# A change to a kernel

A Trainium2 kernel in raw Bass. Each change is traced through the code before it is run; then its result is given, and at the end why.

## The inputs

From the reference program:

~~~python
D_MODEL = 1024
BATCH = 1
SEQ = 256
DEPTH = 2
HEAD_DIM = 64
DIFF_HEADS = 4
DIFF_VDIM = 2 * HEAD_DIM
SB_HEADS = 8
DIFF_WIDTH = DIFF_HEADS * DIFF_VDIM
SB_WIDTH = SB_HEADS * HEAD_DIM
MIX_WIDTH = DIFF_WIDTH + SB_WIDTH
DIFF_QK = DIFF_HEADS * 2 * HEAD_DIM
SB_QK = SB_HEADS * HEAD_DIM
IN_WIDTH = 2 * DIFF_QK + DIFF_WIDTH + 2 * SB_QK + SB_WIDTH
Q_BLOCK = 128
PEER_HEADS = 8
N_KEYS = 128
N_EXPERTS = N_KEYS * N_KEYS
PEER_TOPK = 16
HALF_Q = 128
QUERY_DIM = 2 * HALF_Q
TOKEN_CHUNK = 128
DEEPNORM_ALPHA = (2.0 * DEPTH) ** 0.25
DEEPNORM_BETA = (8.0 * DEPTH) ** -0.25
LN_EPS = 1e-5
RMS_EPS = 1e-5
DH = 64
QBLK = 128
NSA_HEADS = 8
NSA_GROUPS = 2
NSA_R = NSA_HEADS // NSA_GROUPS
L_CMP = 32
D_CMP = 16
CMP_HIDDEN = 128
L_SLC = 64
N_SEL = 8
WINDOW = 512
MLA_HEADS = 4
MLA_NOPE = 64
MLA_ROPE = 32
MLA_V = 64
MLA_Q_LORA = 384
MLA_KV_LORA = 128
ROPE_THETA = 10000.0
FOX_HEADS = 4
XA_HEADS = 4
MEM_LEN = 256
D_FF = 4 * D_MODEL
T5_BUCKETS = 32
T5_MAX_DIST = 128
NEG = -1e30
def setup_inputs(seed=0):
    out = dict(first_inputs(seed))
    for name, value in second_inputs(seed + 1).items():
        if name != "x":
            out[name + "_2"] = value
    return out
def setup_inputs(seed=0):
    import zlib
    import numpy as np
    out = dict(_drawn_inputs(seed))
    spreads = {}
    factors = {'lam_q2': 3.022,
     'subln_g': 4.596,
     'cmp_pe_2': 7.113,
     'mla_q_norm_2': 8.0,
     'mla_kv_norm_2': 8.0}
    for name, (base, spread) in spreads.items():
        noise = np.random.default_rng([zlib.crc32(name.encode()), seed]).standard_normal(out[name].shape)
        drawn = base * np.exp(spread * noise) if base else spread * noise
        out[name] = __import__('jax').numpy.asarray(drawn.astype(out[name].dtype))
    for name, factor in factors.items():
        out[name] = (out[name] * factor).astype(out[name].dtype)
    return out
~~~

## The kernel

This version passes the check below. Parts that the changes do not touch are left out, as marked.

~~~python
import itertools
import math
from contextlib import ExitStack
import numpy as np
import concourse.bass as bass
from concourse import mybir
F32 = mybir.dt.float32
F32R = mybir.dt.float32r
U32 = mybir.dt.uint32
ALU = mybir.AluOpType
ACT = mybir.ActivationFunctionType
AX = mybir.AxisListType
P = 128
SEQ, D = 256, 1024
TT = SEQ // P
# ... lines 16 to 21 left out
HD = 64
A_SMALL = 0
A_PROJ = 1
A_WO = A_PROJ + 12
A_LN1 = A_WO + 4
# ... lines 27 to 60 left out
CONST = {}
_at = 0
for _name, _n in [("ident", P), ("flip", P), ("tri", P), ("ones", P), ("iota", P), ("alibi", 4 * 256), ("causal", 256),
                  ("strict", 384), ("negstrict", 384), ("cum", 256), ("rope", 64), ("cmpok", 30), ("bucket", 384),
                  ("eps", 3)]:
    CONST[_name] = slice(_at, _at + _n)
    _at += _n
CONST_COLS = _at
N_CMP = 15
A_LAM, A_SUBG, A_LINI, A_LOUT = 0, 256, 257, 258
# ... lines 71 to 76 left out
class Steps:
    def __init__(self, eng, sem, start, per_layer, layer):
        self.eng, self.sem, self.n = eng, sem, 0
        self.start, self.per_layer, self.layer = start, per_layer, layer
    def after(self, ins):
        self.n += 1
        ins.then_inc(self.sem, 1)
# ... lines 84 to 90 stand in the diff
        def sb(name, shape, dt=F32):
            return ctx.enter_context(nc.sbuf_tensor(name, shape, dt))
        def sem(name):
            return ctx.enter_context(nc.semaphore(name))
        x = sb("x", [P, TT, D])
        xT = sb("xT", [P, KC, SEQ])
        cs = sb("cs", [P, CONST_COLS])
# ... lines 98 to 111 left out
        ps = [ctx.enter_context(nc.psum_tensor(f"ps{i}", [P, 512], F32)) for i in range(8)]
        ident, tri, ones, iota = (cs[:, CONST[n]] for n in ("ident", "tri", "ones", "iota"))
# ... lines 114 to 116 left out
        def part(name, *shape, dt=F32R):
# ... lines 118 to 120 left out
        tile_h = part("tile_h", 2, TILE)
        x_h, x_l = part("x_h", KC, SEQ), part("x_l", KC, SEQ)
# ... lines 123 to 125 left out
        w_hl = [part("w_even", 2, 512), part("w_odd", 2, 512)]
        over[0] = hot_at
        hot_b, hot_m, hot_a = [], [], []
        for b in range(2):
            hots = part(f"hots{b}", (P + 4 * HALF) * 4, dt=F32).bitcast(BF16)
# ... lines 131 to 135 left out
        def room(n, start=None):
            if start is not None:
                at[0] = start
            at[0] += n
            assert at[0] <= ARENA
            return arena[:, at[0] - n:at[0]]
        def slot(k):
            return ring[:, k % SLOTS, :]
        def low_of(k):
            return ring_l[:, k % SLOTS, :]
        def chunks(k):
            return slot(k).rearrange("p (c n) -> p c n", c=KC)
        slot_full = [sem(f"slot_full{s}") for s in range(SLOTS)]
        tile_done = sem("tile_done")
        small_read = sem("small_read")
        loaded = sem("loaded")
        ln_var, ln_std, ln_x = sem("ln_var"), sem("ln_std"), sem("ln_x")
        xt_mm, xt_ready = sem("xt_mm"), sem("xt_ready")
        dve_step = sem("dve_step")
        stored = sem("stored")
        PA, PB = A_TILES // SLOTS, B_TILES // SLOTS
        def arrived(eng, block, l, k, i=0):
            base = l * PA if block == 1 else l * PB + LAYERS * PA
            eng.wait_ge(slot_full[k % SLOTS], (base + i + (k // SLOTS + 1)) * 16)
        def finished(eng, block, l, k, i=0):
            base = l * A_TILES if block == 1 else l * B_TILES + LAYERS * A_TILES
            eng.wait_ge(tile_done, base + 4 * i + (k + 1))
# ... lines 163 to 175 left out
        def up_tokens(w, src, bank, n=256):
# ... lines 177 to 181 left out
        def down(w, lhs, first, last_tile):
            for j in range(2):
                for tt in range(TT):
                    for half in range(2):
                        last = nc.tensor.matmul(ps[2 * tt + half][:, :], lhs(j, tt),
                                                w[:, j * D + half * 512:j * D + half * 512 + 512],
                                                start=(first and j == 0), stop=(last_tile and j == 1))
            return last
        def pe_turn_x(pe, n=None, tiles=1):
            for tt in range(TT):
                if n is not None:
                    pe.wait_ge(ln_x, n * TT + (tt + 1))
                if n is not None and tt == TT - 1:
                    pe.sem_inc(tile_done, tiles)
# ... lines 196 to 201 left out
        def act_turn_x(act, m):
            for tt in range(TT):
                for g in range(2):
                    act.wait_ge(xt_mm, m * 4 + (2 * tt + g + 1))
                    nc.scalar.activation(xT[:, 4 * g:4 * g + 4, tt * P:(tt + 1) * P],
                                         ps[4 + 2 * tt + g][:, :].rearrange("p (j n) -> p j n", j=4),
                                         ACT.Copy).then_inc(xt_ready, 1)
        def act_norm(act, n):
            act.wait_ge(ln_var, n + 1)
            nc.scalar.activation(std[:, :], mv[:, :, 1], ACT.Sqrt,
                                 bias=cs[:, CONST["eps"]][:, 0:1]).then_inc(ln_std, 1)
# ... lines 213 to 244 left out
        sc_first = sem("sc_first")
        sc_mm, sm_max, sm_exp, sm_p = sem("sc_mm"), sem("sm_max"), sem("sm_exp"), sem("sm_p")
        pt_mm, pt_ev, pv_mm = sem("pt_mm"), sem("pt_ev"), sem("pv_mm")
# ... lines 248 to 281 left out
        def act_units(act, base, units, fill_out=None):
            def exps(u):
# ... lines 284 to 287 left out
                for m in range(2):
                    last = nc.scalar.activation(E[:, u % 2, m, 0:klen], S[:, u % 2, m, 0:klen], ACT.Exp,
                                                bias=negmax[:, u % 2, m:m + 1], accum_out=total[:, u % 2, m:m + 1])
                last.then_inc(sm_exp, 1)
            exps(0)
            for u in range(len(units)):
# ... lines 294 to 301 left out
                nc.scalar.activation(PT[:, u % 2, 0:maps, 0:n, :],
                                     ps[6][:, :].rearrange("p (m k q) -> p m k q", m=2, k=2)[:, 0:maps, 0:n, :],
                                     ACT.Copy).then_inc(pt_ev, 1)
        def dve_units(dve, step, base, units, scale_probs):
            def bias(u):
# ... lines 307 to 315 left out
                elif w["minus"] is None:
                    for m in range(2):
                        last = nc.vector.scalar_tensor_tensor(s[:, m, :], raw[:, m, :], w["scale"], w["table"][m],
                                                              ALU.mult, ALU.add)
                else:
                    for m in range(2):
                        last = nc.vector.scalar_tensor_tensor(s[:, m, :], raw[:, m, :], w["minus"][m], w["table"][m],
                                                              ALU.subtract, ALU.add)
                step.after(last)
                nc.vector.tensor_reduce(negmax[:, u % 2, :], s, AX.X, ALU.max, negate=True).then_inc(sm_max, 1)
            bias(0)
            for u in range(len(units)):
                if u + 1 < len(units):
                    bias(u + 1)
# ... lines 330 to 332 left out
        def plain_scale(unit, u, step):
            klen = unit["keys"]
            if unit["gate"] is not None:
                step.after(nc.vector.tensor_tensor(rsum[:, u % 2, :], rsum[:, u % 2, :], unit["gate"], ALU.mult))
            for m in range(2):
                e = E[:, u % 2, m, 0:klen]
                last = nc.vector.tensor_scalar(e, e, rsum[:, u % 2, m:m + 1], None, ALU.mult)
            return last
        negmax, total, rsum = sb("negmax", [P, 2, 2]), sb("total", [P, 2, 2]), sb("rsum", [P, 2, 2])
        qk = room(16 * SEQ, 0).rearrange("p (b n) -> p b n", b=16)
        vt = room(TT * 1024).rearrange("p (t n) -> p t n", t=TT)
        S = room(1024).rearrange("p (u m k) -> p u m k", u=2, m=2)
        E = room(1024).rearrange("p (u m k) -> p u m k", u=2, m=2)
        PT = room(1024).rearrange("p (u m k q) -> p u m k q", u=2, m=2, k=2)
        shared_top = at[0]
# ... lines 348 to 354 stand in the diff
        elam = room(2)
        q2 = room(16 * SEQ, 0).rearrange("p (b n) -> p b n", b=16)
        sc = room(TT * 16 * P).rearrange("p (t h n) -> p t h n", t=TT, h=16)
        sc2 = room(4 * P).rearrange("p (h n) -> p h n", h=4)
        top = room(TT * 256).rearrange("p (t h n) -> p t h n", t=TT, h=16)
        topi = room(TT * 256).bitcast(U32).rearrange("p (t h n) -> p t h n", t=TT, h=16)
# ... lines 361 to 369 left out
        gexp = room(TT * P).rearrange("p (t h n) -> p t h n", t=TT, h=8)
        gsum = room(8)
        left = room(TT * P).rearrange("p (t n) -> p t n", t=TT)
        assert at[0] <= GATES
        keys = room(TILE, GATES + BLK * 512)
        proj_ev = sem("proj_ev")
# ... lines 376 to 384 stand in the diff
        hot_ready, hot_mm, gate_ev = sem("hot_ready"), sem("hot_mm"), sem("gate_ev")
        u_act, u_prod, wh_ready, u_w = sem("u_act"), sem("u_prod"), sem("wh_ready"), sem("u_w")
        hi_ready, lo_ready, xh_ready, xl_ready = sem("hi_ready"), sem("lo_ready"), sem("xh_ready"), sem("xl_ready")
        hot_rows = sem("hot_rows")
        alibi = cs[:, CONST["alibi"]].rearrange("p (h k) -> p h k", h=4)
        diff_units = []
        for qt in range(TT):
            for h in range(4):
                off = 0 if qt else P
                t = alibi[:, h, off:256]
                diff_units.append(dict(keys=P * (qt + 1), qt=qt, h=h, table=[t, t], scale=1.0, minus=None, gate=None,
                                       turned=1))
        def diff_scores(w, m, out):
            part = slice(64 * m, 64 * m + 64)
            return nc.tensor.matmul(out, qk[part, w["h"], w["qt"] * P:(w["qt"] + 1) * P],
                                    qk[part, 4 + w["h"], 0:w["keys"]], start=True, stop=True)
        def diff_values(w, m, pt):
# ... lines 402 to 404 left out
            for kt in range(n):
                diff_values.last = nc.tensor.matmul(ps[w["qt"]][:, w["h"] * P:(w["h"] + 1) * P], pt[:, kt, :],
                                                    vt[:, kt, w["h"] * P:(w["h"] + 1) * P],
                                                    start=(kt == 0), stop=(kt == n - 1))
            return diff_values.last
        def diff_scale(unit, u, step):
            klen = unit["keys"]
            e = E[:, u % 2, :, 0:klen]
            nc.vector.tensor_scalar(e[:, 0, :], e[:, 0, :], rsum[:, u % 2, 0:1], None, ALU.mult)
            step.after(nc.vector.tensor_tensor(rsum[:, u % 2, 1:2], rsum[:, u % 2, 1:2], neglam, ALU.mult))
            return nc.vector.scalar_tensor_tensor(e[:, 0, :], e[:, 1, :], rsum[:, u % 2, 1:2], e[:, 0, :],
                                                  ALU.mult, ALU.add)
        def tile_chunks(t):
            return t.rearrange("p (c n) -> p c n", c=KC)
        def pe_up(pe, k, s, g, i, j, between=None):
# ... lines 420 to 431 left out
            ins.then_inc(tile_done, 1)
# ... lines 433 to 437 left out
        def pe_down_block(pe, k, s, g, first, last):
            def add(i, j, opens=False, closes=False):
# ... lines 440 to 453 left out
                ins.then_inc(tile_done, 1)
# ... lines 455 to 463 left out
        def act_high(act, block, l, k, i, j):
            arrived(act, block, l, k + j, i)
            finished(act, block, l, k + j - 2, i)
            for hf in range(2):
                n = slice(1024 * hf, 1024 * hf + 1024)
                nc.scalar.activation(tile_h[:, j % 2, n], slot(k + j)[:, n], ACT.Copy).then_inc(hi_ready, 1)
# ... lines 470 to 473 left out
        def act_up_block(act, block, l, k, func, between=None):
            def part(i, first):
# ... lines 476 to 485 left out
        def act_down_block(act, block, l, k, g, func, between=None):
            def part(i, first):
                for j in range(4):
# ... lines 489 to 492 left out
                    nc.scalar.activation(w_hl[j % 2][:, 0, :], hbuf[:, bass.ds(4 * i + j, 1), :].rearrange("p o n -> p (o n)"),
                                         ACT.Copy).then_inc(wh_ready, 1)
                    if first and j == 0:
                        act_apply(act, block, l, k - BLK, BLK // 4 - 1, 3, func)
            part(0, True)
            with act.Fori(1, BLK // 4) as i:
                part(i, False)
        def dve_low(dve, k, s, i, j):
            for hf in range(2):
                n = slice(1024 * hf, 1024 * hf + 1024)
                dve.wait_ge(hi_ready, 2 * s + 8 * i + (2 * j + hf + 1))
                nc.vector.tensor_tensor(low_of(k + j)[:, n], slot(k + j)[:, n], tile_h[:, j % 2, n].bitcast(F32),
# ... lines 505 to 511 left out
        def dve_down_block(dve, k, s, g, factor, gates_built=None):
            with dve.Fori(0, BLK // 4) as i:
                if gates_built is not None:
                    dve.wait_ge(gate_ev, gates_built + 2)
                for j in range(4):
# ... lines 517 to 519 left out
                    nc.vector.tensor_tensor(h2, h2, factor(h2, i, j), ALU.mult).then_inc(u_prod, 1)
# ... lines 521 to 524 left out
        def act_split_x(act, n):
            nc.scalar.activation(x_h[:, :, :], xT[:, :, :], ACT.Copy).then_inc(xh_ready, 1)
# ... lines 527 to 532 left out
        def pe_block1(pe, l):
            pe.wait_ge(small_read, l + 1)
            pe.sem_inc(tile_done, 1)
            pe.wait_ge(xt_ready, l * 8 + 4)
            for j in range(6):
                k = A_PROJ + j
                arrived(pe, 1, l, k)
                if j >= 4:
                    pe.wait_ge(proj_ev, l * 12 + (j - 3))
                (up_features if j < 4 else up_tokens)(chunks(k), xT, 4 + j % 4).then_inc(tile_done, 1)
            pe.wait_ge(proj_ev, l * 12 + 6)
            def proj_piece(u, part):
                at = 12 * u + 6 * part
                for n, m in (divmod(a, 16) for a in range(at, at + 6)):
                    k = A_PROJ + 6 + n
                    if m == 0:
                        arrived(pe, 1, l, k)
                        if n >= 3:
                            pe.wait_ge(proj_ev, l * 12 + 6 + (n - 2))
                    last = up_piece("features" if n < 4 else "tokens", chunks(k), xT, (7, 2, 3)[n % 3], m, m + 1)
                    if m == 15:
                        last.then_inc(tile_done, 1)
            pe_units(pe, l * UNITS_A, diff_units, diff_scores, diff_values, proj_piece)
            pe.wait_ge(pt_ev, l * UNITS_A + UNITS_A)
            pe.wait_ge(proj_ev, l * 12 + 12)
# ... lines 558 to 600 stand in the diff
            pe.wait_ge(keys_ready, l + 1)
            pe.sem_inc(tile_done, 1)
            def key_scores(h):
                pe.wait_ge(wq_ev, l * 8 + (h + 1))
                if h >= 2:
                    pe.wait_ge(key_ev, l * 8 + (h - 1))
                for tt in range(TT):
# ... lines 608 to 613 left out
            for h in range(8):
                arrived(pe, 1, l, A_WQ + h)
                if h >= 2:
                    pe.wait_ge(wq_ev, l * 8 + (h - 1))
                up_features(chunks(A_WQ + h), xT, 4 + h % 2).then_inc(tile_done, 1)
# ... lines 619 to 623 left out
            def plain_up(i, j):
                k = A_EXP + j
                arrived(pe, 1, l, k, i)
                pe.wait_ge(u_act, g + 4 * i + (j + 1))
                up_features(chunks(k), xT, 4 + j % 2).then_inc(tile_done, 1)
# ... lines 629 to 633 left out
            for tt in range(TT):
                pe.wait_ge(chosen_ready, l * TT + (tt + 1))
                for c in range(3):
                    last = nc.tensor.transpose(ps[tt][:, c * P:(c + 1) * P], chosen[:, tt, c, :], ident)
# ... lines 638 to 648 left out
            for j in range(EARLY, BLK):
                arrived(pe, 1, l, A_EXP + j)
# ... lines 651 to 658 left out
                last.then_inc(tile_done, 1)
# ... lines 660 to 671 left out
        def act_block1(act, l):
            act.wait_ge(lam_sum, l + 1)
            nc.scalar.activation(elam, lamp, ACT.Exp).then_inc(lam_exp, 1)
            def proj_out(j, bank):
                finished(act, 1, l, A_PROJ + j)
                src = ps[bank][:, :].rearrange("p (a n) -> p a n", a=2)
                n = j % 6
                if n < 4:
                    to = 8 * (j // 6) + 2 * n
                    scale = HD ** -0.5 if n < 2 else 1.0
                    nc.scalar.activation(qk[:, to:to + 2, :], src, ACT.Copy, scale=scale).then_inc(proj_ev, 1)
                else:
                    c = 512 * (j // 6) + (n - 4) * 256
                    nc.scalar.activation(vt[:, :, c:c + 256], src, ACT.Copy).then_inc(proj_ev, 1)
            for j in range(6):
                proj_out(j, 4 + j % 4)
            def proj_done(u):
                for n in range(6):
                    if (16 * n + 15) // 12 == u - 1:
                        proj_out(6 + n, (7, 2, 3)[n % 3])
            act_units(act, l * UNITS_A, diff_units, proj_done)
            proj_done(UNITS_A)
# ... lines 694 to 724 stand in the diff
            def queries_out(h):
                finished(act, 1, l, A_WQ + h)
                nc.scalar.activation(q2[:, 2 * h:2 * h + 2, :], ps[4 + h % 2][:, :].rearrange("p (a n) -> p a n", a=2),
                                     ACT.Copy).then_inc(wq_ev, 1)
            queries_out(0)
            for h in range(8):
# ... lines 731 to 733 left out
                nc.scalar.activation(sc[:, :, 2 * h:2 * h + 2, :],
                                     ps[6 + h % 2][:, :].rearrange("p (t s n) -> p t s n", t=TT, s=2),
                                     ACT.Copy).then_inc(key_ev, 1)
# ... lines 737 to 740 left out
            for tt in range(TT):
                act.wait_ge(g_diff, l * TT + (tt + 1))
                nc.scalar.activation(gexp[:, tt, :, :], gexp[:, tt, :, :], ACT.Exp).then_inc(g_exp, 1)
            for j in range(EARLY - 8):
                act_apply(act, 1, l, A_EXP, 2, j, ACT.Gelu)
            for tt in range(TT):
                act.wait_ge(sel_mm, l * TT + (tt + 1))
                nc.scalar.activation(selT[:, 0:3, tt * P:(tt + 1) * P, :],
                                     ps[tt][:, 0:3 * P].rearrange("p (s t) -> p s t", s=3).unsqueeze(3)
                                     .to_broadcast([P, 3, P, 2]), ACT.Copy).then_inc(sel_ev, 1)
            def gate_out(base, n, at, b):
                act.wait_ge(hot_mm, base + n + (b + 3))
                nc.scalar.activation(arena[:, bass.ds(at, 512)], ps[6 + b][:, :], ACT.Copy).then_inc(gate_ev, 1)
# ... lines 754 to 773 left out
        def dve_block1(dve, l):
            step = Steps(dve, dve_step, 0, DVE_A, l)
            arrived(dve, 1, l, A_SMALL)
            small = slot(A_SMALL)
            lq = small[:, 0:256].rearrange("p (a b n) -> p a b n", a=2, b=2)
            nc.vector.tensor_copy(smA[:, 0:4], small[:, A_SUBG:A_SUBG + 4])
            step.after(nc.vector.tensor_tensor(lam2.rearrange("p (a n) -> p a n", a=2), lq[:, :, 0, :], lq[:, :, 1, :],
                                               ALU.mult))
            dve.sem_inc(small_read, 1)
            nc.vector.tensor_reduce(lamp, lam2.rearrange("p (a n) -> p a n", a=2), AX.X, ALU.add).then_inc(lam_sum, 1)
            step.after(nc.vector.tensor_scalar(smA[:, 0:1], smA[:, 0:1], smA[:, 2:3], None, ALU.mult))
            dve.wait_ge(lam_exp, l + 1)
# ... lines 786 to 812 stand in the diff
                rows = [(tt, 2 * h + s) for tt in range(TT) for s in range(2)]
                carry_wait()
                for tt, r in rows:
                    last = nc.vector.max(top[:, tt, r, 0:8], sc[:, tt, r, :])
                step.after(last)
                carry_wait()
# ... lines 819 to 829 left out
                for tt in range(TT):
                    t2 = top[:, tt, 2 * h:2 * h + 2, :]
                    last = nc.vector.tensor_tensor(cand[:, tt, :].rearrange("p (a b) -> p a b", a=16),
                                                   t2[:, 0, :].unsqueeze(2).to_broadcast([P, 16, 16]),
                                                   t2[:, 1, :].unsqueeze(1).to_broadcast([P, 16, 16]), ALU.add)
# ... lines 835 to 851 left out
            for tt in range(TT):
                nc.vector.tensor_copy(topf[:, tt, :, :], topi[:, tt, :, :])
                nc.vector.tensor_tensor(gexp[:, tt, :, :], best[:, tt, :, :],
                                        best[:, tt, :, 0:1].to_broadcast([P, 8, 16]), ALU.subtract).then_inc(g_diff, 1)
            dve.wait_ge(g_diff, l * TT + TT)
            for tt in range(TT):
# ... lines 858 to 861 left out
                for s in range(2):
                    for h in range(8):
                        last = nc.vector.tensor_tensor(hot[:, h, :, :],
                                                       half_f[:, s, h, :].unsqueeze(2).to_broadcast([P, 16, 16]),
                                                       iota[:, 0:16].unsqueeze(1).to_broadcast([P, 16, 16]), ALU.is_equal)
                    step.after(last)
                    for h in range(8):
                        last = nc.vector.tensor_tensor(hot[:, h, :, :], hot[:, h, :, :],
                                                       f2[:, h, s, :].unsqueeze(1).to_broadcast([P, 16, 16]), ALU.mult)
                    step.after(last)
                    step.after(nc.vector.tensor_reduce(chosen[:, tt, s, :].rearrange("p (h n) -> p h n", h=8), hot,
                                                       AX.X, ALU.add))
# ... lines 874 to 876 left out
                nc.vector.tensor_tensor(chosen[:, tt, 2, :].rearrange("p (h n) -> p h n", h=8), gexp[:, tt, :, :],
                                        gsum.unsqueeze(2).to_broadcast([P, 8, 16]), ALU.mult).then_inc(chosen_ready, 1)
# ... lines 879 to 976 left out
        b_ev, b_rms, b_root, b_scaled, c_mm, c_ev = (
            sem(n) for n in ("b_ev", "b_rms", "b_root", "b_scaled", "c_mm", "c_ev"))
        q_mm, kv_mm, kv_ev, mla_ready, mt_mm, mt_ev = (
            sem(n) for n in ("q_mm", "kv_mm", "kv_ev", "mla_ready", "mt_mm", "mt_ev"))
        xb_ready, hid_act, kc_mm, kc_ev = sem("xb_ready"), sem("hid_act"), sem("kc_mm"), sem("kc_ev")
        f_y, f_log, f_ready, f_mm, f_cum = (sem(n) for n in ("f_y", "f_log", "f_ready", "f_mm", "f_cum"))
        g_sig, cs_mm, cs_max, cs_exp, cs_p, ct_mm, ct_ev = (
            sem(n) for n in ("g_sig", "cs_mm", "cs_max", "cs_exp", "cs_p", "ct_mm", "ct_ev"))
        ob_ev, sig_ready, br_used, fill_ev = (sem(n) for n in ("ob_ev", "sig_ready", "br_used", "fill_ev"))
        x_ev, xo_ev = sem("x_ev"), sem("xo_ev")
        t_mm, t_ev, t_out, t_in, t_flip, t_ready = (
            sem(n) for n in ("t_mm", "t_ev", "t_out", "t_in", "t_flip", "t_ready"))
# ... lines 989 to 1005 left out
        for pair in range(4):
# ... lines 1007 to 1011 left out
        for pair in range(2):
            for qt in range(TT):
                mix_units.append(unit("mla", pair, qt, scale=96 ** -0.5))
        for pair in range(2):
# ... lines 1016 to 1019 left out
        def b_scores(w, m, out):
            kind, pair, qt = w["kind"], w["pair"], w["qt"]
            q = slice(qt * P, (qt + 1) * P)
            part = slice(64 * m, 64 * m + 64)
# ... lines 1024 to 1037 left out
        def b_values(w, m, pt):
            kind, pair, qt = w["kind"], w["pair"], w["qt"]
            part = slice(64 * m, 64 * m + 64)
            col = qt * P
            h = 2 * pair + m
            if kind in (1, 2):
                bank, v = pair, (lambda kt: vsw[:, kt, (kind - 1) * P + (pair // 2) * HD:][:, 0:HD])
            elif kind == "mla":
                bank, col, v = pair, col + SEQ, (lambda kt: mv2[:, kt, h, :])
            elif kind == "fox":
                bank, col, v = 2 + pair, col + SEQ, (lambda kt: fv[:, kt, h * HD:(h + 1) * HD])
            else:
                bank, v = pair, (lambda kt: xv[:, kt, h * HD:(h + 1) * HD])
# ... lines 1051 to 1060 left out
        def pe_block2(pe, l):
            turns = 4 + 8 * LAYERS + 12 * l
            pe.wait_ge(small_read, LAYERS + l + 1)
            pe.sem_inc(tile_done, 1)
            pe.wait_ge(xt_ready, turns)
            for j in range(12):
# ... lines 1067 to 1072 left out
                up.then_inc(tile_done, 1)
            pe.wait_ge(b_ev, l * 12 + 12)
            pe.wait_ge(xb_ready, l + 1)
            for j in range(2):
                arrived(pe, 2, l, B_CMP + j)
                w = slot(B_CMP + j).rearrange("p (l n) -> p l n", l=16)
                for s in range(2):
                    part = slice(64 * s, 64 * s + 64)
# ... lines 1081 to 1084 left out
                last.then_inc(tile_done, 1)
# ... lines 1086 to 1113 left out
            for tt in range(TT):
                for h in range(8):
                    part = slice(64 * (h % 2), 64 * (h % 2) + 64)
# ... lines 1117 to 1136 left out
            def gate_piece(u, part):
# ... lines 1138 to 1143 left out
                if m == 12:
                    last.then_inc(tile_done, 1)
            pe_units(pe, done_b + l * UNITS_B, mix_units, b_scores, b_values, gate_piece)
            pe.wait_ge(ob_ev, l * 4 + 4)
            for i in range(4):
# ... lines 1149 to 1159 left out
                last.then_inc(tile_done, 1)
            pe.wait_ge(br_used, l * 4 + 4)
            for j in range(4):
                arrived(pe, 2, l, B_MIX + j)
                down(slot(B_MIX + j), lambda i, tt: merged[:, 2 * j + i, tt * P:(tt + 1) * P], j == 0,
                     j == 3).then_inc(tile_done, 1)
# ... lines 1166 to 1169 left out
            up_features(chunks(B_XQ), xT, 4).then_inc(tile_done, 1)
# ... lines 1171 to 1174 left out
            up_tokens(chunks(B_XV), chunks(B_MEM), 6).then_inc(tile_done, 3)
# ... lines 1176 to 1179 left out
            down(slot(B_XO), lambda i, tt: xo[:, i, tt * P:(tt + 1) * P], True, True).then_inc(tile_done, 1)
# ... lines 1181 to 1188 left out
        def act_block2(act, l):
# ... lines 1190 to 1205 left out
            nc.scalar.activation(fa, fy, ACT.Abs).then_inc(f_log, 1)
            act.wait_ge(f_log, l * 3 + 1)
            nc.scalar.activation(fe, fa, ACT.Exp, scale=-1.0).then_inc(f_log, 1)
            act.wait_ge(f_log, l * 3 + 2)
            nc.scalar.activation(fl, fe, ACT.Ln, bias=1.0).then_inc(f_log, 1)
# ... lines 1211 to 1215 left out
            nc.scalar.activation(kcT[:, 0:2 * N_CMP], ps[6][:, 0:2 * N_CMP], ACT.Copy).then_inc(kc_ev, 1)
            nc.scalar.activation(vc[0:N_CMP, :], ps[7][0:N_CMP, 0:P], ACT.Copy).then_inc(kc_ev, 1)
            for tt in range(TT):
# ... lines 1219 to 1221 left out
                nc.scalar.activation(mv2[:, tt, :, :], kv[:, :, HD:2 * HD], ACT.Copy).then_inc(kv_ev, 1)
            for tt in range(TT):
                act.wait_ge(cs_max, l * 2 + (tt + 1))
                s = cS[:, tt, :, 0:CN[tt]]
                nc.scalar.activation(s, s, ACT.Exp).then_inc(cs_exp, 1)
# ... lines 1227 to 1232 left out
            for tt in range(TT):
                for g in range(2):
                    act.wait_ge(ct_mm, l * 4 + (2 * tt + g + 1))
                    nc.scalar.activation(PcT[0:CN[tt], tt, 4 * g:4 * g + 4, :],
                                         ps[4 + 2 * tt + g][0:CN[tt], :].rearrange("p (h q) -> p h q", h=4),
                                         ACT.Copy).then_inc(ct_ev, 1)
            def gate_out(u):
                if u >= 2 and u % 2 == 0:
                    n = u // 2 - 1
                    finished(act, 2, l, B_GATE + n)
                    nc.scalar.activation(sig[:, n // 3, n % 3, :], ps[7][:, :], ACT.Copy).then_inc(fill_ev, 1)
# ... lines 1244 to 1246 left out
            for b in range(4):
                nc.scalar.activation(oT[:, 2 * b:2 * b + 2, :], ps[b][:, :].rearrange("p (a n) -> p a n", a=2),
                                     ACT.Copy).then_inc(ob_ev, 1)
# ... lines 1250 to 1255 left out
            nc.scalar.activation(xq, ps[4][:, :].rearrange("p (a n) -> p a n", a=2), ACT.Copy,
                                 scale=HD ** -0.5).then_inc(x_ev, 1)
            finished(act, 2, l, B_XV)
            nc.scalar.activation(xk, ps[5][:, :].rearrange("p (a n) -> p a n", a=2), ACT.Copy).then_inc(x_ev, 1)
            nc.scalar.activation(xv, ps[6][:, :].rearrange("p (a n) -> p a n", a=2), ACT.Copy).then_inc(x_ev, 1)
            act_units(act, done_b + l * UNITS_B + len(mix_units), mem_units)
            act.wait_ge(pv_mm, done_b + (l + 1) * UNITS_B)
            for b in range(2):
                nc.scalar.activation(xo[:, b, :], ps[b][:, 0:SEQ], ACT.Copy).then_inc(xo_ev, 1)
# ... lines 1265 to 1270 left out
        def dve_block2(dve, l):
# ... lines 1272 to 1285 left out
            nc.vector.tensor_reduce(rms[:, :, 1], sq[:, :, 384:512], AX.X, ALU.add).then_inc(b_rms, 1)
# ... lines 1287 to 1302 left out
            for tt in range(TT):
                dve.wait_ge(c_mm, l * 2 + (tt + 1))
                nc.vector.tensor_tensor(cT[:, :, tt * P:(tt + 1) * P], ps[tt][:, :].rearrange("p (c q) -> p c q", c=4),
                                        smg.unsqueeze(2).to_broadcast([P, 4, P]), ALU.mult).then_inc(c_ev, 1)
# ... lines 1307 to 1333 left out
            for tt in range(TT):
                n = CN[tt]
                first = 31 if tt else 159
# ... lines 1337 to 1358 left out
            for i in range(4):
# ... lines 1360 to 1365 left out
                nc.vector.tensor_tensor(merged[:, 2 * i:2 * i + 2, :].rearrange("p a n -> p (a n)"), sig[:, i, 0, :],
                                        sig[:, i, 2, :], ALU.add).then_inc(br_used, 1)
# ... lines 1368 to 1380 left out
        def _(sp):
            sp.dma_start(x[:, :, :], x_in.rearrange("(t p) n -> p t n", p=P)).then_inc(loaded, 16)
            sp.dma_start(cs[:, :], consts[:, :]).then_inc(loaded, 16)
            sp.dma_start(tab[:, :], table[:, :]).then_inc(loaded, 16)
            for s in range(SLOTS):
                sp.dma_start(slot(s), stream[s, :, :]).then_inc(slot_full[s], 16)
            with sp.Fori(1, ALL_TILES // SLOTS) as g:
                for s in range(SLOTS):
                    sp.wait_ge(tile_done, 4 * g + (s - 3))
# ... lines 1390 to 1395 left out
        def _(pool):
# ... lines 1397 to 1402 left out
        def _(act):
# ... lines 1404 to 1409 left out
            nc.scalar.activation(bd[0:8, :], ps[0][0:8, 0:384], ACT.Copy).then_inc(t_ev, 1)
# ... lines 1411 to 1413 left out
        def _(dve):
# ... lines 1415 to 1427 left out
        def _(pe):
# ... lines 1429 to 1443 left out
def constants():
# ... lines 1445 to 1459 left out
    strict = p < j
    strict = np.concatenate([strict, strict[:, :P]], 1)
# ... lines 1462 to 1467 left out
    for tt in range(TT):
# ... lines 1469 to 1562 left out
~~~

## The check

Each version is built for the chip and then run in the instruction-level simulator with its race detector on. The run must end, and the outputs must be finite and agree with the reference within bounds. A version can fail by a data race, a semaphore race, a deadlock, NaN or inf, wrong values, a read of memory that it has not written, or a refusal by the build. The simulator fills memory that was never written with NaN and refuses most reads of bytes that still belong to an earlier tile.

## Change 1, to the kernel above

~~~diff
--- before.py
+++ after.py
@@ -84,7 +84,7 @@
         self.eng.wait_ge(self.sem, self.layer * self.per_layer + (self.start + self.n))
     def close(self):
         assert self.n == self.per_layer, f"{self.n} steps"
-DVE_A, DVE_B = 128, 115
+DVE_A, DVE_B = 124, 115
 def program(nc, stream, x_in, consts, table, scratch, out):
     ctx = ExitStack()
     with ctx:
@@ -348,7 +348,8 @@
         mixT = room(8 * SEQ).rearrange("p (b n) -> p b n", b=8)
         O = room(TT * 512).rearrange("p (t n) -> p t n", t=TT)
         Osq = room(TT * 512).rearrange("p (t n) -> p t n", t=TT)
-        sb_e, sb_l, sb_sp, sb_z, sb_f, sb_w = (room(768).rearrange("p (u n) -> p u n", u=2) for _ in range(6))
+        sb_z, sb_l = (room(8 * 384).rearrange("p (h n) -> p h n", h=8) for _ in range(2))
+        sb_w = room(768).rearrange("p (u n) -> p u n", u=2)
         smA = room(512)
         lam2, lamp, ms, rs = room(128), room(2), room(8), room(8)
         neglam = room(1)
@@ -376,9 +377,9 @@
         lam_sum, lam_exp = sem("lam_sum"), sem("lam_exp")
         o_copied, ms_ready, ms_root, o_scaled, ot_mm, mix_ready = (
             sem(n) for n in ("o_copied", "ms_ready", "ms_root", "o_scaled", "ot_mm", "mix_ready"))
-        z_mm, z_log, z_fail, z_sum, z_exp_in, z_w, z_pv, z_out = (
-            sem(n) for n in ("z_mm", "z_log", "z_fail", "z_sum", "z_exp_in", "z_w", "z_pv", "z_out"))
-        z_abs, z_exp = sem("z_abs"), sem("z_exp")
+        z_mm, z_kept, z_abs, z_exp, z_log, z_fail = (
+            sem(n) for n in ("z_mm", "z_kept", "z_abs", "z_exp", "z_log", "z_fail"))
+        z_sum, z_exp_in, z_w, z_pv, z_out = (sem(n) for n in ("z_sum", "z_exp_in", "z_w", "z_pv", "z_out"))
         keys_ready, wq_ev, key_mm, key_ev = sem("keys_ready"), sem("wq_ev"), sem("key_mm"), sem("key_ev")
         g_diff, g_exp, chosen_ready, sel_mm, sel_ev = (
             sem(n) for n in ("g_diff", "g_exp", "chosen_ready", "sel_mm", "sel_ev"))
@@ -558,43 +559,64 @@
             def sb_scores(h):
                 part = slice(64 * (h % 2), 64 * (h % 2) + 64)
                 q, kk = 8 + h // 2, 12 + h // 2
+                bank = ps[4 + h % 4]
+                if h >= 4:
+                    pe.wait_ge(z_kept, l * 8 + (h - 3))
+                nc.tensor.matmul(bank[:, 0:SEQ], qk[part, kk, 0:P], qk[part, q, :], start=True, stop=True)
+                nc.tensor.matmul(bank[:, SEQ:SEQ + P], qk[part, kk, P:SEQ], qk[part, q, P:SEQ],
+                                 start=True, stop=True).then_inc(z_mm, 1)
+            def sb_sums(h):
+                pe.wait_ge(z_fail, l * 4 + (h // 2 + 1))
                 if h >= 2:
-                    pe.wait_ge(z_fail, l * 8 + (h - 1))
-                nc.tensor.matmul(ps[4 + h % 2][:, 0:SEQ], qk[part, kk, 0:P], qk[part, q, :], start=True, stop=True)
-                nc.tensor.matmul(ps[4 + h % 2][:, SEQ:SEQ + P], qk[part, kk, P:SEQ], qk[part, q, P:SEQ],
-                                 start=True, stop=True).then_inc(z_mm, 1)
-            sb_scores(0)
-            for h in range(8):
-                if h + 1 < 8:
-                    sb_scores(h + 1)
-                pe.wait_ge(z_fail, l * 8 + (h + 1))
-                if h:
-                    pe.wait_ge(z_exp_in, l * 8 + h)
-                f = sb_f[:, h % 2, :]
-                nc.tensor.matmul(ps[6][:, 0:SEQ], tri, f[:, 0:SEQ], start=True, stop=False)
-                nc.tensor.matmul(ps[6][:, P:SEQ], ones, f[:, SEQ:SEQ + P], start=False, stop=True)
-                nc.tensor.matmul(ps[6][:, SEQ:SEQ + P], tri, f[:, SEQ:SEQ + P], start=True,
+                    pe.wait_ge(z_exp_in, l * 8 + (h - 1))
+                f, bank = sb_l[:, h, :], ps[4 + h % 2]
+                nc.tensor.matmul(bank[:, 0:SEQ], tri, f[:, 0:SEQ], start=True, stop=False)
+                nc.tensor.matmul(bank[:, P:SEQ], ones, f[:, SEQ:SEQ + P], start=False, stop=True)
+                nc.tensor.matmul(bank[:, SEQ:SEQ + P], tri, f[:, SEQ:SEQ + P], start=True,
                                  stop=True).then_inc(z_sum, 1)
+            def sb_values(h):
                 pe.wait_ge(z_w, l * 8 + (h + 1))
-                bank = 7 if h // 2 % 2 == 0 else 2
+                bank = ps[6 + h // 2 % 2]
                 part = slice(64 * (h % 2), 64 * (h % 2) + 64)
                 if h % 2 == 0 and h >= 4:
                     pe.wait_ge(z_out, l * 4 + (h // 2 - 1))
                 v = slice(512 + 64 * h, 512 + 64 * h + 64)
                 w = sb_w[:, h % 2, :]
-                nc.tensor.matmul(ps[bank][part, 0:SEQ], vt[:, 0, v], w[:, 0:SEQ], start=True, stop=False)
-                nc.tensor.matmul(ps[bank][part, P:SEQ], vt[:, 1, v], w[:, SEQ:SEQ + P], start=False,
+                nc.tensor.matmul(bank[part, 0:SEQ], vt[:, 0, v], w[:, 0:SEQ], start=True, stop=False)
+                nc.tensor.matmul(bank[part, P:SEQ], vt[:, 1, v], w[:, SEQ:SEQ + P], start=False,
                                  stop=True).then_inc(z_pv, 1)
+            def out_piece(j, first):
+                w = slot(A_WO + j)
+                for m in range(first, first + 2):
+                    b, tt, half = m // 4, m // 2 % 2, m % 2
+                    last = nc.tensor.matmul(ps[2 * tt + half][:, :], mixT[:, 2 * j + b, tt * P:(tt + 1) * P],
+                                            w[:, b * D + half * 512:b * D + half * 512 + 512],
+                                            start=(j == 0 and b == 0), stop=False)
+                return last
+            for h in range(8):
+                sb_scores(h)
             for tt in range(TT):
                 pe.wait_ge(o_scaled, l * TT + (tt + 1))
                 for h in range(4):
-                    last = nc.tensor.transpose(ps[4 + tt][:, h * P:(h + 1) * P], O[:, tt, h * P:(h + 1) * P], ident)
+                    last = nc.tensor.transpose(ps[2 + tt][:, h * P:(h + 1) * P], O[:, tt, h * P:(h + 1) * P], ident)
                 last.then_inc(ot_mm, 1)
+            pe.wait_ge(z_kept, l * 8 + 8)
+            sb_sums(0)
+            sb_sums(1)
             pe.wait_ge(mix_ready, l * TT + TT)
+            for h in range(8):
+                if h % 4 == 0:
+                    arrived(pe, 1, l, A_WO + h // 4)
+                last = out_piece(h // 4, h % 4 * 2)
+                if h % 4 == 3:
+                    last.then_inc(tile_done, 1)
+                sb_values(h)
+                if h + 2 < 8:
+                    sb_sums(h + 2)
             pe.wait_ge(z_out, l * 4 + 4)
-            for j in range(4):
+            for j in range(2, 4):
                 arrived(pe, 1, l, A_WO + j)
-                down(slot(A_WO + j), lambda i, tt: mixT[:, 2 * j + i, tt * P:(tt + 1) * P], j == 0,
+                down(slot(A_WO + j), lambda i, tt: mixT[:, 2 * j + i, tt * P:(tt + 1) * P], False,
                      j == 3).then_inc(tile_done, 1)
             pe_turn_x(pe, l * 2)
             pe.wait_ge(xt_ready, l * 8 + 8)
@@ -694,31 +716,39 @@
             act.wait_ge(pv_mm, l * UNITS_A + UNITS_A)
             for tt in range(TT):
                 nc.scalar.activation(O[:, tt, :], ps[tt][:, :], ACT.Copy).then_inc(o_copied, 1)
+            def sb_abs(pair):
+                act.wait_ge(z_kept, l * 8 + (2 * pair + 2))
+                nc.scalar.activation(sb_l[:, 2 * pair:2 * pair + 2, :], sb_z[:, 2 * pair:2 * pair + 2, :],
+                                     ACT.Abs).then_inc(z_abs, 1)
+            def sb_out(pair):
+                act.wait_ge(z_pv, l * 8 + (2 * pair + 2))
+                nc.scalar.activation(mixT[:, 4 + pair, :], ps[6 + pair % 2][:, 0:SEQ], ACT.Copy).then_inc(z_out, 1)
+            sb_abs(0)
+            for pair in range(4):
+                if pair + 1 < 4:
+                    sb_abs(pair + 1)
+                act.wait_ge(z_abs, l * 4 + (pair + 1))
+                e = sb_l[:, 2 * pair:2 * pair + 2, :]
+                nc.scalar.activation(e, e, ACT.Exp, scale=-1.0).then_inc(z_exp, 1)
+            act.wait_ge(ms_ready, l + 1)
+            nc.scalar.activation(rs, ms, ACT.Sqrt, scale=1.0 / P, bias=cs[:, CONST["eps"]][:, 0:1]).then_inc(ms_root, 1)
+            for half in range(2):
+                act.wait_ge(z_exp, l * 4 + (2 * half + 2))
+                e = sb_l[:, 4 * half:4 * half + 4, :]
+                nc.scalar.activation(e, e, ACT.Ln, bias=1.0).then_inc(z_log, 1)
+            for tt in range(TT):
+                act.wait_ge(ot_mm, l * TT + (tt + 1))
+                nc.scalar.activation(mixT[:, 0:4, tt * P:(tt + 1) * P],
+                                     ps[2 + tt][:, :].rearrange("p (h q) -> p h q", h=4), ACT.Copy,
+                                     scale=smA[:, A_SUBG - 256:A_SUBG - 255]).then_inc(mix_ready, 1)
             for h in range(8):
-                u = h % 2
-                act.wait_ge(z_mm, l * 8 + (h + 1))
-                if h >= 2:
-                    act.wait_ge(z_fail, l * 8 + (h - 1))
-                nc.scalar.activation(sb_e[:, u, :], ps[4 + u][:, 0:384], ACT.Abs).then_inc(z_abs, 1)
-                act.wait_ge(z_abs, l * 16 + (2 * h + 1))
-                nc.scalar.activation(sb_e[:, u, :], sb_e[:, u, :], ACT.Exp, scale=-1.0).then_inc(z_abs, 1)
-                act.wait_ge(z_abs, l * 16 + (2 * h + 2))
-                nc.scalar.activation(sb_l[:, u, :], sb_e[:, u, :], ACT.Ln, bias=1.0).then_inc(z_log, 1)
                 act.wait_ge(z_exp_in, l * 8 + (h + 1))
                 if h >= 2:
                     act.wait_ge(z_pv, l * 8 + (h - 1))
-                nc.scalar.activation(sb_w[:, u, :], sb_z[:, u, :], ACT.Exp).then_inc(z_w, 1)
-                if h % 2:
-                    act.wait_ge(z_pv, l * 8 + (h + 1))
-                    bank = 7 if h // 2 % 2 == 0 else 2
-                    nc.scalar.activation(mixT[:, 4 + h // 2, :], ps[bank][:, 0:SEQ], ACT.Copy).then_inc(z_out, 1)
-            act.wait_ge(ms_ready, l + 1)
-            nc.scalar.activation(rs, ms, ACT.Sqrt, scale=1.0 / P, bias=cs[:, CONST["eps"]][:, 0:1]).then_inc(ms_root, 1)
-            for tt in range(TT):
-                act.wait_ge(ot_mm, l * TT + (tt + 1))
-                nc.scalar.activation(mixT[:, 0:4, tt * P:(tt + 1) * P],
-                                     ps[4 + tt][:, :].rearrange("p (h q) -> p h q", h=4), ACT.Copy,
-                                     scale=smA[:, A_SUBG - 256:A_SUBG - 255]).then_inc(mix_ready, 1)
+                nc.scalar.activation(sb_w[:, h % 2, :], sb_z[:, h, :], ACT.Exp).then_inc(z_w, 1)
+                if h >= 2 and h % 2 == 0:
+                    sb_out(h // 2 - 1)
+            sb_out(3)
             arrived(act, 1, l, A_KEYS)
             nc.scalar.activation(keys, slot(A_KEYS), ACT.Copy).then_inc(keys_ready, 1)
             act_norm(act, l * 2)
@@ -786,27 +816,41 @@
             step.after(nc.vector.tensor_tensor(neglam, elam[:, 1:2], elam[:, 0:1], ALU.subtract))
             step.after(nc.vector.tensor_tensor(neglam, neglam, smA[:, 1:2], ALU.subtract))
             dve_units(dve, step, l * UNITS_A, diff_units, diff_scale)
+            strict, negstrict = cs[:, CONST["strict"]], cs[:, CONST["negstrict"]]
+            def sb_keep(h):
+                dve.wait_ge(z_mm, l * 8 + (h + 1))
+                nc.vector.tensor_tensor(sb_z[:, h, :], ps[4 + h % 4][:, 0:384], strict, ALU.add).then_inc(z_kept, 1)
+            def sb_fail(pair):
+                dve.wait_ge(z_log, l * 2 + (pair // 2 + 1))
+                z, f = sb_z[:, 2 * pair:2 * pair + 2, :], sb_l[:, 2 * pair:2 * pair + 2, :]
+                step.after(nc.vector.scalar_tensor_tensor(f, z, 0.0, f, ALU.max, ALU.add))
+                nc.vector.tensor_tensor(f, f, negstrict.unsqueeze(1).to_broadcast([P, 2, 384]),
+                                        ALU.mult).then_inc(z_fail, 1)
+            def sb_add(h):
+                dve.wait_ge(z_sum, l * 8 + (h + 1))
+                nc.vector.tensor_tensor(sb_z[:, h, :], ps[4 + h % 2][:, 0:384], sb_z[:, h, :],
+                                        ALU.add).then_inc(z_exp_in, 1)
+            for h in range(4):
+                sb_keep(h)
             dve.wait_ge(o_copied, l * TT + TT)
             step.after(nc.vector.tensor_tensor(Osq, O, O, ALU.mult))
             nc.vector.tensor_reduce(ms, Osq.rearrange("p t (h n) -> p (t h) n", h=4), AX.X, ALU.add).then_inc(ms_ready, 1)
-            strict, negstrict = cs[:, CONST["strict"]], cs[:, CONST["negstrict"]]
-            for h in range(8):
-                u = h % 2
-                z = ps[4 + u][:, 0:384]
-                dve.wait_ge(z_log, l * 8 + (h + 1))
-                if h >= 2:
-                    dve.wait_ge(z_w, l * 8 + (h - 1))
-                nc.vector.tensor_tensor(sb_z[:, u, :], z, strict, ALU.add)
-                step.after(nc.vector.scalar_tensor_tensor(sb_sp[:, u, :], z, 0.0, sb_l[:, u, :], ALU.max, ALU.add))
-                nc.vector.tensor_tensor(sb_f[:, u, :], sb_sp[:, u, :], negstrict, ALU.mult).then_inc(z_fail, 1)
-                dve.wait_ge(z_sum, l * 8 + (h + 1))
-                nc.vector.tensor_tensor(sb_z[:, u, :], ps[6][:, 0:384], sb_z[:, u, :], ALU.add).then_inc(z_exp_in, 1)
+            for h in range(4, 8):
+                sb_keep(h)
             dve.wait_ge(ms_root, l + 1)
             step.after(nc.vector.reciprocal(rs, rs))
             for tt in range(TT):
                 o = O[:, tt, :].rearrange("p (h n) -> p h n", h=4)
                 r = rs[:, 4 * tt:4 * tt + 4].unsqueeze(2).to_broadcast([P, 4, P])
                 nc.vector.tensor_tensor(o, o, r, ALU.mult).then_inc(o_scaled, 1)
+            dve.wait_ge(z_kept, l * 8 + 8)
+            sb_fail(0)
+            sb_fail(1)
+            for pair in range(4):
+                sb_add(2 * pair)
+                sb_add(2 * pair + 1)
+                if pair + 2 < 4:
+                    sb_fail(pair + 2)
             dve_norm(dve, step, l * 2, 1, l, A_LN1)
             for h in range(8):
                 dve.wait_ge(key_ev, l * 8 + (h + 1))
~~~

### Trace

1. Hunks in order.
 - `DVE_A` goes from 128 to 124.
 - The six two-slot `sb_*` buffers become eight-head `sb_z` and `sb_l` and a two-slot `sb_w`.
 - `z_kept` is new; `z_abs`, `z_exp`, `z_log` and `z_fail` get new per-layer counts.
 - PE: scores go to banks 4..7, sums to 4/5, values to 6/7 and O transposes to 2/3. The first two output tiles (banks 0..3) are interleaved with the heads.
 - ACT: Abs writes `sb_l`, Exp and Ln run in place on `sb_l`, then mixT and the per-head Exp.
 - DVE: keep, fail and add stages.

2. Step count. The removed loop called `step.after` once per head, 8 calls. The new `sb_fail` calls it once per pair, 4 calls. 128 - 8 + 4 = 124, which matches `DVE_A`. The Osq and reciprocal steps are kept.

3. Space. The old six buffers took 4608 words and the new ones take 3072 + 3072 + 768 = 6912, so growth is 2304 words. The block-1 region ends at shared_top 9216, + 2048 + 1024 + 1024 + 6912 + 512 + 146 + 1 + 2 = 20885. ARENA, GATES and BLK are on left-out lines. The `keys` room ends at GATES + BLK*512 + 2048, and GATES lies above more than 10000 words of q2, sc, sc2, top, topi, gexp and left. The total cannot be closed here and stays a modest risk. If `keys` overlaps this region, ACT writes it only after `sb_out(3)`, whose `z_pv` 8 follows the last use of sb_l, sb_z and sb_w.

4. Score banks. Are banks 4..7 free for heads 0..3, which have no wait? PE has passed `pt_ev` for all units, which covers the diff probability chain and bank 6. It has also passed `proj_ev` l*12+12, covering ACT's reads of 7, 2 and 3. Head 4 reuses bank 4 after `z_kept` 1, the keep of head 0. Head 7 reuses bank 7 after `z_kept` 4. Each keep reads one bank after that head's `z_mm`, while PE writes another, so no bank collision arises.

5. In-place chain on sb_l.
 - `sb_abs(0)` waits `z_kept` 2, reads sb_z heads 0,1 and writes sb_l.
 - The Exp of pair 0 waits `z_abs` 1. `sb_abs(1)` is already issued, but ACT is strict FIFO and the first increment belongs to pair 0. Pair 3 waits `z_abs` 4.
 - Ln of half 0 waits `z_exp` 2 and half 1 waits 4, exactly the Exps that wrote those heads.
 - `sb_fail(pair)` waits `z_log` pair//2+1: values 1,1,2,2.
 - Its first op ends in `step.after`, whose wait separates it from the multiply that reads f.
 All same-engine read-after-writes therefore carry a semaphore, as the Trainium skill's VectorE page demands.

6. Arithmetic. Abs now reads z + strict rather than the raw score. Where the mask keeps an entry, strict should add 0 (its constant is left out), so log(1+exp(-|z|)) + max(z,0) is unchanged. Elsewhere a large negative z gives Exp 0, Ln(1) = 0 and max 0. `negstrict` then masks those places as before. `sb_add` uses z + strict, as the old sb_z did. A finite mask gives no NaN.

7. Does `sb_add` overwrite sb_z while ACT still reads it for Abs? `z_sum` follows `z_fail`, which follows `z_log`, `z_exp` and `z_abs`. The DVE keep is covered by `dve.wait_ge(z_kept, l * 8 + 8)`. ACT's final Exp waits `z_exp_in` h+1. No open access.

8. Sums. `sb_sums(0)` and `(1)` write banks 4 and 5. The last readers were the keeps of heads 4 and 5, closed by `z_kept` 8 on PE. `sb_sums(2)` waits `z_fail` 2 and `z_exp_in` 1, so `sb_add(0)` has read bank 4. `sb_sums(7)` waits `z_fail` 4 and `z_exp_in` 6, the add of head 5. The three matmuls open with start, accumulate columns 128:256, then start columns 256:384. That last clear touches bits only, after accumulation has ended, so the data stands.

9. Values. Pair 0 uses bank 6, pair 1 bank 7, pair 2 bank 6, pair 3 bank 7. Head 0's bank was last read by keep 6, covered. Head 4 waits `z_out` 1 and head 6 waits `z_out` 2. Even and odd heads write partitions 0:64 and 64:128, different quadrants, so one start does not clear the other's bits. ACT writes sb_w[h%2] after `z_pv` h-1, freeing the slot of head h-2.

10. Could the orders deadlock? DVE keeps 0..3, waits `o_copied` (ACT gives it before the Abs work), signals `ms_ready`, then keeps 4..7. PE's heads 4..7 need only keeps 0..3. ACT finishes the Exps, gives `ms_root`, then Ln, then waits `ot_mm`. DVE scales O without needing Ln, PE transposes, ACT gives `mix_ready`.
 PE meanwhile issues sums 0 and 1, needing `z_fail` 1, which needs Ln half 0: already issued ahead of ACT's `ot_mm` wait. Then values(0) needs `z_w` 1, from add 0. At h=2 ACT gives `z_w` 3 before `sb_out(0)` waits `z_pv` 2. PE values(4) needs `z_out` 1, already reachable. At h=6 ACT gives `z_w` 7, then waits `z_pv` 6; `sb_out(3)` waits `z_pv` 8. DVE `sb_fail(2)` follows adds 0 and 1, and `sb_sums(4)` needs it only after values(2). No cycle.

11. Output pieces. h=0 gives m=0,1 (b 0, banks 0,1, start). h=1 gives m=2,3 (banks 2,3, start). h=2,3 use b=1 without start. h=4..7 do j=1 without start. `down` then runs j=2,3 with first False and stops at j=3. Every bank gets one start and all eight mixT blocks. `tile_done` still rises once per tile, in order.
 Banks 2,3 held the O transposes; `mix_ready` l*TT+TT puts ACT's reads before out_piece. Banks 0,1 were read by the O copies, ordered through `o_copied`, `o_scaled`, `ot_mm` and `mix_ready`. Blocks 0..3 are complete at `mix_ready`; 4..7 are read after `z_out` 4. The interleaved groups lie in banks 4..7, other zero regions.

12. After the section, `pe_turn_x` reuses banks 4..7. values(7) waited `z_w` 8, hence `z_exp_in` 8, so DVE's reads of 4,5 are over; `z_out` 4 covers 6,7. Operands are plain SBUF views or one PSUM input per DVE op, fp32, on legal engines. One extra semaphore is small against the 256 on the core, of which some are reserved.

13. Weighing. No fault found. The riskiest new access is `out_piece` writing banks 2 and 3, just used for the O transposes, closed by `pe.wait_ge(mix_ready, l * TT + TT)`. Next is the in-place sb_l chain, closed by the `z_abs`, `z_exp` and `z_log` waits. What remains is the unseen arena size and any hidden use of a removed buffer name. The forecast is that the version passes.

Verdict before the run: it passes the check (chance of passing: 88 in 100).

### Result

The version passed the check. It also gave the right result on a Trainium2 chip.

## Why change 1 passed

A near version failed with a data race:

~~~text
PsumBankConflict: PSUM bank conflict (core 0): Activation READ(ps4) and the earlier DVE READ(ps4) both use PSUM bank 4, partitions 0-31, and nothing orders them: the earlier instruction is DVE instruction #64 and engine Activation is only synchronized with DVE instructions through #63.
Prior Instruction I-2851 : DVE TensorTensor wait:S[z_mm]>=R[DVE_tmp_2684] out=[dt.float32@arena_set+13312:[[35840, 128], [1, 384]]] in=[dt.float32@ps4_set:[[512, 128], [1, 384]], dt.float32@cs_set+1920:[[3425, 128], [1, 384]]] op=AluOpType.add  update:S[z_kept]++1
[cut]
~~~

From that version to this one:

~~~diff
--- before.py
+++ after.py
@@ -563,5 +563,4 @@
                 if h >= 4:
                     pe.wait_ge(z_kept, l * 8 + (h - 3))
-                    pe.wait_ge(z_abs, l * 8 + (h - 3))
                 nc.tensor.matmul(bank[:, 0:SEQ], qk[part, kk, 0:P], qk[part, q, :], start=True, stop=True)
                 nc.tensor.matmul(bank[:, SEQ:SEQ + P], qk[part, kk, P:SEQ], qk[part, q, P:SEQ],
@@ -603,5 +602,4 @@
                 last.then_inc(ot_mm, 1)
             pe.wait_ge(z_kept, l * 8 + 8)
-            pe.wait_ge(z_abs, l * 8 + 8)
             sb_sums(0)
             sb_sums(1)
@@ -719,20 +717,22 @@
             for tt in range(TT):
                 nc.scalar.activation(O[:, tt, :], ps[tt][:, :], ACT.Copy).then_inc(o_copied, 1)
-            def sb_abs(h):
-                act.wait_ge(z_mm, l * 8 + (h + 1))
-                nc.scalar.activation(sb_l[:, h, :], ps[4 + h % 4][:, 0:384], ACT.Abs).then_inc(z_abs, 1)
+            def sb_abs(pair):
+                act.wait_ge(z_kept, l * 8 + (2 * pair + 2))
+                nc.scalar.activation(sb_l[:, 2 * pair:2 * pair + 2, :], sb_z[:, 2 * pair:2 * pair + 2, :],
+                                     ACT.Abs).then_inc(z_abs, 1)
             def sb_out(pair):
                 act.wait_ge(z_pv, l * 8 + (2 * pair + 2))
                 nc.scalar.activation(mixT[:, 4 + pair, :], ps[6 + pair % 2][:, 0:SEQ], ACT.Copy).then_inc(z_out, 1)
             sb_abs(0)
-            for h in range(8):
-                if h + 1 < 8:
-                    sb_abs(h + 1)
-                act.wait_ge(z_abs, l * 8 + (h + 1))
-                nc.scalar.activation(sb_l[:, h, :], sb_l[:, h, :], ACT.Exp, scale=-1.0).then_inc(z_exp, 1)
+            for pair in range(4):
+                if pair + 1 < 4:
+                    sb_abs(pair + 1)
+                act.wait_ge(z_abs, l * 4 + (pair + 1))
+                e = sb_l[:, 2 * pair:2 * pair + 2, :]
+                nc.scalar.activation(e, e, ACT.Exp, scale=-1.0).then_inc(z_exp, 1)
             act.wait_ge(ms_ready, l + 1)
             nc.scalar.activation(rs, ms, ACT.Sqrt, scale=1.0 / P, bias=cs[:, CONST["eps"]][:, 0:1]).then_inc(ms_root, 1)
             for half in range(2):
-                act.wait_ge(z_exp, l * 8 + (4 * half + 4))
+                act.wait_ge(z_exp, l * 4 + (2 * half + 2))
                 e = sb_l[:, 4 * half:4 * half + 4, :]
                 nc.scalar.activation(e, e, ACT.Ln, bias=1.0).then_inc(z_log, 1)
~~~

The easiest place to break was banks 4 to 7, where each score is needed both for Abs and for `sb_z`. In this version only DVE reads the scores from PSUM: `sb_keep` adds `strict` from `ps[4 + h % 4]` into `sb_z`. ACT takes Abs from `sb_z` in SBUF, behind `act.wait_ge(z_kept, l * 8 + (2 * pair + 2))`.

The near version's `sb_abs(h)` read `ps[4 + h % 4]` after only `z_mm`, the same signal that releases `sb_keep(h)`. The message names a DVE read of ps4 writing arena offset 13312, which is head 0 of `sb_z` (9216 + 2048 + 1024 + 1024). The ACT instruction is cut off, but it must be `sb_abs(0)`: the next Abs on that bank, `sb_abs(4)`, waits for `z_mm` 5, which PE gives only after `z_kept` 1. The two PE waits on `z_abs` kept a later matmul off a bank ACT still read, but did not order ACT's and DVE's reads of the same head's score. They can go because ACT no longer reads those banks for Abs.

The rule is in the message and in the Trainium skill's PSUM page: two engines on one bank and quadrant at once collide, reads against reads included. In the kernel before the change, DVE's read of the scores waited on `z_log`, which followed ACT's Abs. Later reuse is held by `z_kept` 8, `z_exp_in` and `z_out`.

The trace in hindsight. The forecast was right. Step 5 carried the deciding fact: `sb_abs(0)` "waits `z_kept` 2, reads sb_z". For the scores in banks 4 to 7, step 4 weighed only PE against DVE, and no step asked whether ACT and DVE read one bank together, the near version's fault. Step 13 ranked banks 2 and 3 as riskiest instead.

Recounted: 128 - 8 + 4 = 124, and 20885 words. Step 3 left the arena total open; the pass settles that it fits, and the message's row step of 35840 for the arena agrees. Step 4's claim about the earlier users of banks 4 to 6 rests partly on left-out lines, as does step 6's mask value; the pass supports both.

To carry over. When a change splits the work on a PSUM score between two engines, check that their reads of the same bank are ordered against each other, not merely both after the matmul; moving one reader to an SBUF copy behind the copy's semaphore closes it.
